# A change to a kernel

A Trainium2 kernel in Tile. Each change is traced through the code before it is run; then its result is given, and at the end why.

## The reference

~~~python
import jax, jax.numpy as jnp
from jax import lax
import numpy as np
D_MODEL = 1024
BATCH = 1
SEQ = 512
DEPTH = 1
CHUNK = 64
Q_BLOCK = 128
N_META = 16
SB_HEADS = 8
SB_HEAD_DIM = 64
GLA_HEADS = 4
GLA_HEAD_DK = 128
GLA_HEAD_DV = 256
GATE_RANK = 16
GATE_TAU = 16.0
D_FF = 2816
CONV_W = 3
N_BRANCHES = 2
EPS = 1e-6
SB_WIDTH = SB_HEADS * SB_HEAD_DIM
GLA_K_WIDTH = GLA_HEADS * GLA_HEAD_DK
GLA_V_WIDTH = GLA_HEADS * GLA_HEAD_DV
IN_WIDTHS = (SB_WIDTH, SB_WIDTH, SB_WIDTH, GLA_K_WIDTH, GLA_K_WIDTH, GLA_V_WIDTH, GLA_V_WIDTH, GATE_RANK, N_BRANCHES * D_MODEL)
IN_TOTAL = 3 * SB_WIDTH + 2 * GLA_K_WIDTH + 2 * GLA_V_WIDTH + GATE_RANK + N_BRANCHES * D_MODEL
kernel_name = "hybrid_stickbreak_gla_convffn_block"
def _rmsnorm(x, g):
    xf = x.astype(jnp.float32)
    y = xf * lax.rsqrt(jnp.mean(xf * xf, axis=-1, keepdims=True) + EPS)
    return (y * g.astype(jnp.float32)).astype(x.dtype)
def _split_cols(a, widths):
    outs, start = [], 0
    for w in widths:
        outs.append(a[..., start:start + w])
        start += w
    return outs
def _heads(a, n_heads):
    b, l, _ = a.shape
    return a.reshape(b, l, n_heads, -1).transpose(0, 2, 1, 3)
def _stick_breaking(q, k, v):
    b, h, lp, dh = q.shape
    nb = lp // Q_BLOCK
    scale = dh ** -0.5
    kpos = jnp.arange(lp)
    qb = q.reshape(b, h, nb, Q_BLOCK, dh).transpose(2, 0, 1, 3, 4)
    def block(args):
        qi, i = args
        z = jnp.einsum('bhqd,bhkd->bhqk', qi, k).astype(jnp.float32) * scale
        qpos = i * Q_BLOCK + jnp.arange(Q_BLOCK)
        strict = kpos[None, :] < qpos[:, None]
        u = jnp.where(strict, jax.nn.log_sigmoid(-z), 0.0)
        tail = lax.cumsum(u, axis=3, reverse=True) - u
        w = jnp.where(strict, jnp.exp(jax.nn.log_sigmoid(z) + tail), 0.0)
        return jnp.einsum('bhqk,bhkd->bhqd', w.astype(v.dtype), v)
    out = lax.map(block, (qb, jnp.arange(nb)))
    return out.transpose(1, 2, 0, 3, 4).reshape(b, h, lp, dh)
def _gla(q, k, v, g):
    b, h, lp, dk = q.shape
    dv = v.shape[-1]
    nc = lp // CHUNK
    def to_chunks(a):
        return a.reshape(b, h, nc, CHUNK, a.shape[-1]).transpose(2, 0, 1, 3, 4)
    qc, kc, vc, gc = to_chunks(q), to_chunks(k), to_chunks(v), to_chunks(g)
    causal = jnp.tril(jnp.ones((CHUNK, CHUNK), dtype=bool))
    def step(state, inp):
        qi, ki, vi, gi = inp
        cum = jnp.cumsum(gi, axis=2)
        diff = cum[:, :, :, None, :] - cum[:, :, None, :, :]
        decay = jnp.exp(jnp.where(causal[None, None, :, :, None], diff, -jnp.inf))
        att = jnp.einsum('bhtd,bhsd,bhtsd->bhts', qi, ki, decay)
        o = jnp.einsum('bhts,bhsv->bhtv', att, vi) + jnp.einsum('bhtd,bhdv->bhtv', qi * jnp.exp(cum), state)
        last = cum[:, :, -1:, :]
        state = jnp.exp(last[:, :, 0, :])[..., None] * state + jnp.einsum('bhsd,bhsv->bhdv', ki * jnp.exp(last - cum), vi)
        return state, o
    state0 = jnp.zeros((b, h, dk, dv), jnp.float32)
    _, oc = lax.scan(step, state0, (qc, kc, vc, gc))
    return oc.transpose(1, 2, 0, 3, 4).reshape(b, h, lp, dv)
def _causal_dwconv(a, w, bias):
    a_p = jnp.pad(a, ((0, 0), (CONV_W - 1, 0), (0, 0)))
    y = lax.conv_general_dilated(a_p, w[:, None, :].astype(a.dtype), window_strides=(1,), padding='VALID',
                                 dimension_numbers=('NWC', 'WIO', 'NWC'), feature_group_count=a.shape[-1])
    return y + bias.astype(a.dtype)
def setup_inputs(seed: int = 0) -> dict:
    key = jax.random.key(seed)
    ks = jax.random.split(key, 20)
    f32 = jnp.float32
    def nrm(k, shape, scale):
        return jax.random.normal(k, shape, f32) * scale
    def gain(k, n):
        return 1.0 + 0.02 * jax.random.normal(k, (DEPTH, n), f32)
    return {
        "x": nrm(ks[0], (BATCH, SEQ, D_MODEL), 1.0),
        "meta_tokens": nrm(ks[1], (N_META, D_MODEL), 1.0),
        "norm_mix_pre": gain(ks[2], D_MODEL),
        "w_in": nrm(ks[3], (DEPTH, D_MODEL, IN_TOTAL), D_MODEL ** -0.5),
        "w_gk_up": nrm(ks[4], (DEPTH, GATE_RANK, GLA_K_WIDTH), GATE_RANK ** -0.5),
        "b_gk": nrm(ks[5], (DEPTH, GLA_K_WIDTH), 0.1),
        "gla_head_norm": gain(ks[6], GLA_HEAD_DV),
        "w_sb_out": nrm(ks[7], (DEPTH, SB_WIDTH, D_MODEL), SB_WIDTH ** -0.5),
        "w_gla_out": nrm(ks[8], (DEPTH, GLA_V_WIDTH, D_MODEL), GLA_V_WIDTH ** -0.5),
        "w_o": nrm(ks[9], (DEPTH, D_MODEL, D_MODEL), D_MODEL ** -0.5),
        "norm_mix_post": gain(ks[10], D_MODEL),
        "norm_ffn_pre": gain(ks[11], D_MODEL),
        "w_ffn_up": nrm(ks[12], (DEPTH, D_MODEL, D_FF), D_MODEL ** -0.5),
        "w_ffn_gate": nrm(ks[13], (DEPTH, D_MODEL, D_FF), D_MODEL ** -0.5),
        "conv_w": nrm(ks[14], (DEPTH, CONV_W, D_FF), CONV_W ** -0.5),
        "conv_b": nrm(ks[15], (DEPTH, D_FF), 0.02),
        "w_ffn_down": nrm(ks[16], (DEPTH, D_FF, D_MODEL), D_FF ** -0.5),
        "norm_ffn_post": gain(ks[17], D_MODEL),
    }
def reference(x, meta_tokens, norm_mix_pre, w_in, w_gk_up, b_gk, gla_head_norm, w_sb_out, w_gla_out, w_o,
              norm_mix_post, norm_ffn_pre, w_ffn_up, w_ffn_gate, conv_w, conv_b, w_ffn_down, norm_ffn_post):
    b, s, _ = x.shape
    L = s + N_META
    Lp = -(-L // Q_BLOCK) * Q_BLOCK
    meta = jnp.broadcast_to(meta_tokens[None].astype(x.dtype), (b, N_META, D_MODEL))
    h = jnp.concatenate([meta, x], axis=1)
    for l in range(DEPTH):
        hn = _rmsnorm(h, norm_mix_pre[l])
        hn_p = jnp.pad(hn, ((0, 0), (0, Lp - L), (0, 0)))
        proj = hn_p @ w_in[l]
        sb_q, sb_k, sb_v, g_q, g_k, g_v, g_r, g_lr, merge = _split_cols(proj, IN_WIDTHS)
        sb = _stick_breaking(_heads(sb_q, SB_HEADS), _heads(sb_k, SB_HEADS), _heads(sb_v, SB_HEADS))
        sb = sb.transpose(0, 2, 1, 3).reshape(b, Lp, SB_WIDTH)[:, :L]
        glog = jax.nn.log_sigmoid((g_lr @ w_gk_up[l] + b_gk[l]).astype(jnp.float32)) / GATE_TAU
        gq = _heads(g_q, GLA_HEADS).astype(jnp.float32) * (GLA_HEAD_DK ** -0.5)
        gk = _heads(g_k, GLA_HEADS).astype(jnp.float32)
        gv = _heads(g_v, GLA_HEADS).astype(jnp.float32)
        o = _gla(gq, gk, gv, _heads(glog, GLA_HEADS))
        o = _rmsnorm(o, gla_head_norm[l])
        o = o.transpose(0, 2, 1, 3).reshape(b, Lp, GLA_V_WIDTH)[:, :L].astype(h.dtype)
        o = o * jax.nn.silu(g_r[:, :L])
        gates = jax.nn.sigmoid(merge[:, :L])
        gate_sb, gate_gla = gates[..., :D_MODEL], gates[..., D_MODEL:]
        mix = (gate_sb * (sb @ w_sb_out[l]) + gate_gla * (o @ w_gla_out[l])) @ w_o[l]
        h = h + _rmsnorm(mix, norm_mix_post[l])
        hn = _rmsnorm(h, norm_ffn_pre[l])
        up = hn @ w_ffn_up[l]
        act = jax.nn.gelu(_causal_dwconv(up, conv_w[l], conv_b[l]), approximate=True)
        ffn = (act * (hn @ w_ffn_gate[l])) @ w_ffn_down[l]
        h = h + _rmsnorm(ffn, norm_ffn_post[l])
    return h[:, N_META:]
_drawn_inputs = setup_inputs
def setup_inputs(seed=0):
    import zlib
    import numpy as np
    out = dict(_drawn_inputs(seed))
    spreads = {}
    factors = {'gla_head_norm': 4.892,
     'norm_mix_post': 3.547,
     'norm_ffn_pre': 3.407,
     'conv_b': 4.79,
     'norm_ffn_post': 4.973}
    for name, (base, spread) in spreads.items():
        noise = np.random.default_rng([zlib.crc32(name.encode()), seed]).standard_normal(out[name].shape)
        drawn = base * np.exp(spread * noise) if base else spread * noise
        out[name] = __import__('jax').numpy.asarray(drawn.astype(out[name].dtype))
    for name, factor in factors.items():
        out[name] = (out[name] * factor).astype(out[name].dtype)
    return out
~~~

## The kernel

This version passes the check below. Parts that the changes do not touch are left out, as marked.

~~~python
import math
from contextlib import ExitStack
import concourse.bass as bass
import concourse.tile as tile
from concourse import mybir
from concourse.masks import make_identity
from concourse._compat import with_exitstack
F32 = mybir.dt.float32
F32R = mybir.dt.float32r
I32 = mybir.dt.int32
AF = mybir.ActivationFunctionType
ALU = mybir.AluOpType
PSUM = bass.MemoryType.PSUM
P = 128
D = 1024
KT = D // P
NM = 16
SEQ = 512
T = NM + SEQ
SPLIT = 272
T0 = 14
TQ = T - T0
ALL = ((0, SPLIT), (SPLIT, T))
LATE = ((T0, SPLIT), (SPLIT, T))
OUTS = ((0, SPLIT - T0), (SPLIT - T0, TQ))
FFNS = ((0, 256), (256, TQ))
SBH, SBD = 8, 64
GH, GK, GV = 4, 128, 256
RANK = 16
FF = 2816
FT = FF // P
EPS = 1e-6
SET_LN_EXP = 6
C_SBQ, C_SBK, C_SBV = 0, 512, 1024
C_GQ, C_GK, C_GV, C_GR, C_LR = 1536, 2048, 2560, 3584, 4608
C_MSB, C_MGLA = 4624, 5648
CHUNKS = [(0, 128), (128, 128), (256, 128), (384, 128), (512, 16)]
WARM = 6
EASY = 4
GA = 3
CUT = 12
WIDE, LEVELS = (64, 32), (16, 8, 4, 2, 1)
@with_exitstack
def block_kernel(ctx: ExitStack, tc: tile.TileContext, x, meta_tokens, norm_mix_pre, w_in, w_gk_up, b_gk,
# ... lines 45 to 53 left out
    psm = ctx.enter_context(tc.tile_pool(name="psm", bufs=2, space=PSUM))
    pss = ctx.enter_context(tc.tile_pool(name="pss", bufs=2, space=PSUM))
    cst = ctx.enter_context(tc.tile_pool(name="cst", bufs=1))
    wp = ctx.enter_context(tc.tile_pool(name="wp", bufs=3))
    def mmt(name):
        return psm.tile([P, 1024], F32, tag="mm", name=name)
    def pst(name, tag="s"):
        return pss.tile([P, 512], F32, tag=tag, name=name)
    def f32(ap):
        return ap.bitcast(F32)
    def load_w(src, nk, name, hi_out=None, lo_out=None, lo_eng=pool, into=None):
        ncol = src.shape[-1]
        raw = wp.tile([P, nk, ncol], F32, tag="raw", name=f"raw_{name}")
        sp.dma_start(raw, src)
        if hi_out is None:
            hi_out = (into or wp).tile([P, nk, ncol], F32R, tag="wh", name=f"wh_{name}", bufs=2)
            lo_out = (into or wp).tile([P, nk, ncol], F32R, tag="wl", name=f"wl_{name}", bufs=2)
        act.copy(hi_out, raw)
        lo_eng.tensor_tensor(out=lo_out, in0=raw, in1=f32(hi_out), op=ALU.subtract)
        return hi_out, lo_out
    def cols(w, c0, n=P):
        return w[:, c0 : c0 + n].rearrange("(k p) m -> p k m", p=P)
    def wrows(w, k0, nk, c0, c1):
        return w[k0 * P : (k0 + nk) * P, c0:c1].rearrange("(k p) m -> p k m", p=P)
    def proj(w, xh, xl, segs, name, apart=False):
        wh, wl = w
        nk, m = wh.shape[1], wh.shape[2]
        (l0, l1), (_, l2) = segs
        pt = mmt(f"pt_{name}")
        segs = [(pt[:m, 512 - l1 + l0 : 512], l0, l1), (pt[:m, 512 : 512 + l2 - l1], l1, l2)]
        steps = [(k, a, b) for k in range(nk) for a, b in ((wh, xh), (wh, xl), (wl, xh))]
        for grp in ([[s] for s in segs] if apart else [segs]):
            for n, (k, a, b) in enumerate(steps):
                for dst, lo, hi in grp:
                    pe.matmul(dst, a[:, k, :], b[:, k, lo:hi], start=n == 0, stop=n == len(steps) - 1)
        return pt[:m, 512 - l1 + l0 : 512 + l2 - l1]
    last_exp = [None]
    def rstd_of(pl, ss, n, name, between=None):
        shp = list(ss.shape)
        r0 = pl.tile(shp, F32, tag=f"rs_r{shp[1]}", name=f"r0_{name}")
        act.activation(r0, ss, AF.Ln, scale=1.0 / n, bias=epst[: shp[0]])
        last_exp[0] = act.activation(r0, r0, AF.Exp, scale=-0.5)
        v = pl.tile(shp, F32, tag=f"rs_v{shp[1]}", name=f"v_{name}")
# ... lines 97 to 99 left out
        a = pl.tile(shp, F32, tag=f"rs_a{shp[1]}", name=f"a_{name}")
# ... lines 101 to 106 left out
        return a
    def split(hi, lo, src):
        act.copy(hi, src)
        dve.tensor_tensor(out=lo, in0=src, in1=f32(hi), op=ALU.subtract)
    def split_v(hi, lo, src):
        dve.tensor_copy(hi, src)
        dve.tensor_tensor(out=lo, in0=src, in1=f32(hi), op=ALU.subtract)
    def tables(n):
        return act.add_instruction(mybir.InstLoadActFuncSet(
            act_func_set_id=n, name=nc.get_next_instruction_name(), engine=mybir.EngineType.Activation, ins=[], outs=[]))
    def sigmoid(pl, x, m, nm, bufs=1, tag="lse", out=None):
        e = pl.tile(list(x.shape), F32, tag=tag, name=f"lse{nm}", bufs=bufs)
# ... lines 119 to 130 left out
    epst = cst.tile([P, 1], F32, name="epst")
    dve.memset(epst, EPS)
    tables(SET_LN_EXP)
    ident = cst.tile([P, P], F32, name="ident")
    make_identity(nc, ident)
    p00 = ExitStack()
    p0c = p00.enter_context(tc.tile_pool(name="p0c", bufs=1, side="right"))
    tri = cst.tile([P, P], F32R, name="tri")
    neg1 = cst.tile([P, P], F32R, name="neg1")
    ucum = cst.tile([P, P], F32, name="ucum")
    tmpc = p0c.tile([P, P], F32, name="tmpc")
    pool.memset(tmpc, -1.0)
    pool.tensor_copy(neg1, tmpc)
    pool.affine_select(out=tmpc, in_=tmpc, compare_op=ALU.is_ge, fill=0.0, base=0, pattern=[[-1, P]], channel_multiplier=1)
    pool.tensor_copy(tri, tmpc)
    pool.memset(ucum, 1.0 / 16.0)
    pool.affine_select(out=ucum, in_=ucum, compare_op=ALU.is_ge, fill=0.0, base=0, pattern=[[1, P]], channel_multiplier=-1)
    ghT = cst.tile([P, 2], F32, name="ghT")
    cw = cst.tile([P, 4, FT], F32, name="cw")
    p1 = ExitStack()
    ph = p1.enter_context(tc.tile_pool(name="ph", bufs=1))
    hnh = ph.tile([P, KT, T], F32R, name="hnh")
    hnl = ph.tile([P, KT, T], F32R, name="hnl")
    gT = cst.tile([P, KT], F32, name="gT")
    g1T = cst.tile([P, KT], F32, name="g1T")
    g2T = cst.tile([P, KT], F32, name="g2T")
    mT = cst.tile([P, NM - T0, KT], F32, name="mT")
    last_yg = [None]
    last_hi = [None]
    def split_g(pl, hi, lo, src, g, nm, lo_eng=dve):
        y = pl.tile([P, *src.shape[1:]], F32, tag="yg", name=f"yg{nm}", bufs=4)
        last_yg[0] = dve.tensor_tensor(out=y, in0=src, in1=g.unsqueeze(2).broadcast_to(list(src.shape)), op=ALU.mult)
        last_hi[0] = act.copy(hi, y)
        return lo_eng.tensor_tensor(out=lo, in0=y, in1=f32(hi), op=ALU.subtract)
    def diagonal(pl, r, n, nm):
        d = pl.tile([P, P], F32, tag="dr", name=f"dr{nm}", bufs=2)
        dve.tensor_scalar(out=d[:n, :n], in0=ident[:n, :n], scalar1=r, scalar2=None, op0=ALU.mult)
        return d[:n, :n]
    with tc.tile_pool(name="p0", bufs=2, side="right") as p0:
        xts = {i: p0.tile([P, D], F32, name=f"xt{i}", bufs=1) for i in range(1, 5)}
        xm = p0.tile([P, P], F32, name="xm", bufs=1)
        g8 = p0.tile([KT, P], F32, name="g8", bufs=1)
# ... lines 173 to 176 left out
        def warm(n, nm):
            tp = pst(f"warm{nm}", "z")
            for _ in range(n):
                pe.matmul(tp[:, :P], ident, ident, start=True, stop=True)
        warm(10, 0)
        tp = pst("g")
        pe.transpose(tp[:, :KT], g8, ident[:KT, :KT])
        act.copy(gT, tp[:, :KT])
        same = p0.tile([P, P], F32, name="same", bufs=1)
        pool.memset(same, 1.0)
        sv = same.rearrange("p (t k) -> p t k", k=KT)
        pool.affine_select(out=sv, in_=sv, compare_op=ALU.is_ge, fill=0.0, base=0, pattern=[[-KT, NM], [0, KT]], channel_multiplier=1)
        sel = pool.affine_select(out=sv, in_=sv, compare_op=ALU.is_ge, fill=0.0, base=KT - 1, pattern=[[KT, NM], [0, KT]], channel_multiplier=-1)
        def stats(i, after=None):
            xt = xts.get(i, xm)
            junk = p0.tile([P, D], F32, tag="junk", name=f"junk{i}", bufs=1)
            ss = p0.tile([P, 1], F32, tag="ss", name=f"ss{i}")
            with tc.issue_after(after.ins) if after else ExitStack():
                act.activation(junk[:, : xt.shape[1]], xt, AF.Square, accum_out=ss)
            if not i:
                tp = pst("ssm")
                pe.matmul(tp[:, :1], same, ss, start=True, stop=True)
                ss = tp[:, :1]
            return diagonal(p0, rstd_of(p0, ss, D, f"in{i}"), P, f"in{i}")
        def turned(i, dr):
            if not i:
                tp = pst("tpm")
                last_tp[0] = pe.matmul(tp[:, :P], xm, dr, start=True, stop=True)
                split_g(p0, hnh[:, :, :NM], hnl[:, :, :NM], tp[:, :P].rearrange("p (t k) -> p k t", k=KT), gT, "m")
                return
            t = slice(NM + (i - 1) * P, NM + i * P)
            for b in range(2):
                tp = pst(f"tp{i}_{b}", "sz"[i % 2])
                for k in range(4):
                    c = (4 * b + k) * P
                    last_tp[0] = pe.matmul(tp[:, k * P : (k + 1) * P], xts[i][:, c : c + P], dr, start=True, stop=True)
                ks = slice(4 * b, 4 * b + 4)
                low = split_g(p0, hnh[:, ks, t], hnl[:, ks, t], tp.rearrange("p (k t) -> p k t", k=4), gT[:, ks], f"{i}_{b}", LO[i][b])
            return low
        last_tp = [None]
        LO = {1: (pool, pool), 2: (dve, pool), 3: (dve, pool), 4: (dve, pool)}
# ... lines 218 to 236 left out
        cr = p0.tile([FT, 4, P], F32, name="cr", bufs=1)
# ... lines 238 to 240 left out
        for t, src in ((ghT, gla_head_norm[0]), (g1T, norm_mix_post[0]), (g2T, norm_ffn_pre[0]), (mT, meta_tokens[T0:, :])):
            n = src.shape[0] // P if len(src.shape) == 1 else src.shape[0] * KT
            r = p0.tile([n, P], F32, name=f"small{len(small)}", bufs=1)
            sp.dma_start(r, src.rearrange("(k p) -> k p" if len(src.shape) == 1 else "t (k p) -> (t k) p", p=P))
            small.append((t, r, n))
        with tc.issue_after(last_tp[0].ins):
            tp = pst("cwt")
            for r in range(4):
                pe.transpose(tp[:, r * FT : (r + 1) * FT], cr[:, r, :], ident[:FT, :FT])
            o = 4 * FT
            for t, r, n in small:
                pe.transpose(tp[:, o : o + n], r, ident[:n, :n])
                o += n
        act.copy(cw, tp[:, : 4 * FT].rearrange("p (r m) -> p r m", r=4))
        o = 4 * FT
        for t, r, n in small:
            src = tp[:, o : o + n]
            dve.tensor_copy(t, src.rearrange("p (t k) -> p t k", k=KT) if t is mT else src)
            o += n
    p00.close()
    p2 = ExitStack()
    po_ = p2.enter_context(tc.tile_pool(name="po_", bufs=1, side="right"))
    oh = po_.tile([P, 8, TQ], F32R, name="oh")
    ol = po_.tile([P, 8, TQ], F32R, name="ol")
    pst_ = p2.enter_context(tc.tile_pool(name="stg", bufs=1, side="right"))
    def sb_proj(j):
        r = []
        for nm, c0 in (("k", C_SBK), ("q", C_SBQ), ("v", C_SBV)):
            t = pst_.tile([P, T], F32, tag=nm, name=f"raw_{nm}{j}")
            act.copy(t, proj(load_w(cols(w_in, c0 + j * P), KT, f"s{nm}{j}"), hnh, hnl, ALL, f"s{nm}{j}"))
            r.append(t)
        return r
    with ExitStack() as pgs:
        pgc = pgs.enter_context(tc.tile_pool(name="pgc", bufs=1))
        mk = {}
        mkd = pgc.tile([P, T], F32, name="mkd")
        for h in LEVELS:
            with tc.issue_after(low4.ins) if h < EASY else ExitStack():
                m = pgc.tile([P, 264], F32, name=f"mk{h}")
                pool.memset(m, 1.0)
                v3 = m[:, :64].rearrange("p (b i) -> p b i", i=h)
                pool.affine_select(out=v3, in_=v3, compare_op=ALU.is_ge, fill=0.0, base=0,
                                   pattern=[[-2 * h, 64 // h], [0, h]], channel_multiplier=1)
                pool.affine_select(out=v3, in_=v3, compare_op=ALU.is_ge, fill=0.0, base=h - 1,
                                   pattern=[[2 * h, 64 // h], [0, h]], channel_multiplier=-1)
                if h <= 8:
                    vt = m[:, 256:264].rearrange("p (b i) -> p b i", i=h)
                    pool.affine_select(out=vt, in_=vt, compare_op=ALU.is_ge, fill=0.0, base=-112,
                                       pattern=[[-2 * h, 8 // h], [0, h]], channel_multiplier=1)
                    pool.affine_select(out=vt, in_=vt, compare_op=ALU.is_ge, fill=0.0, base=112 + h - 1,
                                       pattern=[[2 * h, 8 // h], [0, h]], channel_multiplier=-1)
                with tc.issue_after(last_yg[0].ins):
                    dve.tensor_copy(m[:, 64:256].rearrange("p (c t) -> p c t", c=3), m[:, :64].unsqueeze(1).broadcast_to([P, 3, 64]))
                mk[h] = m
        with ExitStack():
            pool.memset(mkd, 1.0)
            pool.affine_select(out=mkd[:, 512:], in_=mkd[:, 512:], compare_op=ALU.is_equal, fill=0.0, base=-112,
                               pattern=[[-1, 16]], channel_multiplier=1)
        with tc.issue_after(last_yg[0].ins):
            dve.tensor_copy(mkd[:, :512].rearrange("p (c t) -> p c t", c=4), ident.unsqueeze(1).broadcast_to([P, 4, P]))
        G = pgc.tile([P, 5, 512], F32, name="G")
        with tc.tile_pool(name="plr", bufs=2) as plr:
            wst = plr.tile([P, KT, 48], F32R, name="wst", bufs=1)
            pool.memset(f32(wst), 0.0)
            rlr = plr.tile([P, KT, RANK], F32, name="rlr", bufs=1)
# ... lines 306 to 310 left out
            wg = plr.tile([P, 512], F32R, name="wg", bufs=1)
            pool.memset(f32(wg), 0.0)
            rwg = plr.tile([RANK, 512], F32, name="rwg", bufs=1)
# ... lines 314 to 318 left out
            bbc = plr.tile([P, 512], F32, name="bbc", bufs=1)
            sp.dma_start(bbc, b_gk[0].partition_broadcast(P))
            gst = plr.tile([P, T], F32R, name="gst", bufs=1)
            pool.memset(f32(gst), 0.0)
            for lo, hi in ALL:
                lr = pst(f"lr{lo}", "z")[:, : hi - lo]
                for k in range(KT):
                    for b, xx in enumerate((hnh, hnl)):
                        pe.matmul(lr[:48], wst[:, k, :], xx[:, k, lo:hi], start=k == 0 and b == 0, stop=k == KT - 1 and b == 1)
                act.copy(gst[0:RANK, lo:hi], lr[0:RANK])
                act.copy(gst[64 : 64 + RANK, lo:hi], lr[0:RANK])
                act.copy(gst[96 : 96 + RANK, lo:hi], lr[32 : 32 + RANK])
                dve.tensor_tensor(out=gst[32 : 32 + RANK, lo:hi], in0=lr[0:RANK], in1=f32(gst[0:RANK, lo:hi]), op=ALU.subtract)
            for c, (t, n) in enumerate(CHUNKS):
                pc = pst(f"pg{c}", "sz"[c % 2])
                pe.matmul(pc[:n], gst[:, t : t + n], wg, start=True, stop=True)
                X = plr.tile([P, 512], F32, tag="X", name=f"X{c}", bufs=5)
                dve.tensor_tensor(out=X[:n], in0=pc[:n], in1=bbc[:n], op=ALU.add)
                e = plr.tile([P, 512], F32, tag="e", name=f"e{c}", bufs=5)
# ... lines 338 to 341 left out
        def gla_proj(h):
            r = []
            for nm, c0, sc in (("k", C_GK + h * P, 1.0), ("q", C_GQ + h * P, GK ** -0.5)):
                w = first[nm] if h == 0 else load_w(cols(w_in, c0), KT, f"g{nm}{h}")
                pt = proj(w, hnh, hnl, ALL, f"g{nm}{h}", apart=h == 0)
                t = pgc.tile([P, T], F32, tag=f"g{nm}", name=f"g{nm}{h}", bufs=2)
                act.mul(t, pt, sc)
                r.append(t)
            vT = pgc.tile([P, 2, T], F32, tag="gv", name=f"gv{h}", bufs=2)
            for u in range(2):
                pt = proj(load_w(cols(w_in, C_GV + (2 * h + u) * P), KT, f"gv{h}_{u}", lo_eng=pool if h or u else dve), hnh, hnl, ALL, f"gv{h}_{u}")
                act.copy(vT[:, u, :], pt)
            return (*r, vT)
        pg = pgs.enter_context(tc.tile_pool(name="pg", bufs=1))
        kts = [pg.tile([P, T], F32, name=f"kt{i}") for i in range(2)]
        for kt in kts:
            pool.memset(kt, 0.0)
        def gla(h, k, q, vT):
            pt = mmt(f"cum{h}")
            for c, (t, n) in enumerate(CHUNKS):
                pe.matmul(pt[:, t : t + n], G[:n, c, h * P : (h + 1) * P], ucum[:n, :n], start=True, stop=True)
            cum = pg.tile([P, T], F32, tag="cum", name=f"cum{h}", bufs=1)
            act.copy(cum, pt[:, :T])
            attT = pg.tile([P, T], F32, tag="attT", name=f"attT{h}", bufs=1)
            pool.memset(attT, 0.0)
            def factors(lv, n, kt):
                nb = n // (2 * lv)
                cv = cum[:, :n].rearrange("p (b l) -> p b l", l=2 * lv)
                Dt = pg.tile([P, T], F32, tag="D", name=f"D{h}_{lv}", bufs=2)
# ... lines 371 to 374 left out
                qt = pg.tile([P, 264], F32, tag="qt", name=f"qt{h}_{lv}", bufs=2)
                kv = k[:, :n].rearrange("p (b l) -> p b l", l=2 * lv)
                qv = q[:, :n].rearrange("p (b l) -> p b l", l=2 * lv)
                ktv = kt[:, :n].rearrange("p (b l) -> p b l", l=2 * lv)
                qtv = qt[:, : n // 2].rearrange("p (b l) -> p b l", l=lv)
                dve.tensor_tensor(out=ktv[:, :, :lv], in0=kv[:, :, :lv], in1=dv[:, :, :lv], op=ALU.mult)
                dve.tensor_tensor(out=qtv, in0=qv[:, :, lv:], in1=dv[:, :, lv:], op=ALU.mult)
                return qt
            av = attT[:, :512].rearrange("p (c t) -> p c t", c=4)
            for lv in WIDE:
                kt = kts[lv == 32]
                qt = factors(lv, 512, kt)
                pl = pst(f"pl{h}_{lv}", "z")
                for b in range(4 * 64 // lv):
                    c, r = divmod(b * lv, 64)
                    pe.matmul(pl[2 * r : 2 * r + lv, c * lv : c * lv + lv], kt[:, 2 * lv * b : 2 * lv * b + lv],
                              qt[:, b * lv : b * lv + lv], start=True, stop=True, skip_group_check=True)
                for r in range(0, 128, 2 * lv):
                    act.copy(av[r : r + lv, :, r + lv : r + 2 * lv], pl[r : r + lv, : 4 * lv].rearrange("p (c t) -> p c t", c=4))
            for i, lv in enumerate(LEVELS):
                n = 512 if lv >= 16 else T
                kt = kts[i % 2]
                qt = factors(lv, n, kt)
                pl = pst(f"pl{h}_{lv}", "z")
                for c in range(4):
                    pe.matmul(pl[:, c * 64 : c * 64 + 64], kt[:, c * P : (c + 1) * P], qt[:, c * 64 : c * 64 + 64], start=True, stop=True)
                if n == T:
                    pe.matmul(pl[:, 256:264], kt[:, 400:528], qt[:, 256:264], start=True, stop=True)
                dve.copy_predicated(attT[:, :n].rearrange("p (b l) -> p b l", l=2 * lv)[:, :, lv:],
                                    mk[lv][:, : n // 2].rearrange("p (b l) -> p b l", l=lv).bitcast(I32),
                                    pl[:, : n // 2].rearrange("p (b l) -> p b l", l=lv))
            pt = mmt(f"dg{h}")
            for c, (t, n) in enumerate(CHUNKS):
                s0 = t if n == P else T - P
                pe.matmul(pt[:, t : t + n], k[:, s0 : s0 + P], q[:, t : t + n], start=True, stop=True)
            dve.copy_predicated(attT, mkd.bitcast(I32), pt[:, :T])
            ah = pg.tile([P, T], F32R, tag="ah", name=f"ah{h}", bufs=1)
            al = pg.tile([P, T], F32R, tag="al", name=f"al{h}", bufs=1)
            split(ah, al, attT)
            vh = pg.tile([P, 5, GV], F32R, tag="vh", name=f"vh{h}", bufs=1)
            vl = pg.tile([P, 5, GV], F32R, tag="vl", name=f"vl{h}", bufs=1)
            for c0, ncs in ((0, 2), (2, 2), (4, 1)):
                tp = pst(f"vt{h}_{c0}")
                for c in range(ncs):
                    t = CHUNKS[c0 + c][0] if c0 + c < 4 else T - P
                    for u in range(2):
                        pe.transpose(tp[:, (2 * c + u) * P : (2 * c + u + 1) * P], vT[:, u, t : t + P], ident)
                tv = tp[:, : ncs * GV].rearrange("p (c v) -> p c v", c=ncs)
                split(vh[:, c0 : c0 + ncs, :], vl[:, c0 : c0 + ncs, :], tv)
            eq = pg.tile([P, T], F32, tag="D", name=f"eq{h}", bufs=2)
            act.activation(eq[:, P:], cum[:, P:], AF.Exp)
            dve.tensor_tensor(out=eq[:, P:], in0=eq[:, P:], in1=q[:, P:], op=ALU.mult)
            qh = pg.tile([P, T - P], F32R, tag="qh", name=f"qh{h}", bufs=1)
            ql = pg.tile([P, T - P], F32R, tag="ql", name=f"ql{h}", bufs=1)
            split(qh, ql, eq[:, P:])
            el = pg.tile([P, 4], F32, tag="el", name=f"el{h}", bufs=2)
            cc = cum[:, :512].rearrange("p (c t) -> p c t", c=4)
            act.activation(el.unsqueeze(2), cc[:, :, P - 1 : P], AF.Exp)
            kd = pg.tile([P, T], F32, tag="D", name=f"kd{h}", bufs=2)
# ... lines 434 to 438 left out
            for c in range(4):
                pe.transpose(tp[:, c * P : (c + 1) * P], kd[:, c * P : (c + 1) * P], ident)
            kh = pg.tile([P, 512], F32R, tag="kh", name=f"kh{h}", bufs=1)
            kl = pg.tile([P, 512], F32R, tag="kl", name=f"kl{h}", bufs=1)
            split(kh, kl, tp)
            ob = pg.tile([P, 5, GV], F32, tag="ob", name=f"ob{h}", bufs=1)
            ss = pg.tile([P, 5], F32, tag="ss", name=f"gss{h}", bufs=2)
            dve.memset(ss, 1.0)
            junk = pg.tile([P, GV], F32, tag="gj", name=f"gj{h}", bufs=1)
            S = None
            for c, (t, n) in enumerate(CHUNKS):
                po = pst(f"po{h}_{c}")
                ops = [(ah[:, t : t + n], vh[:, c, :]), (ah[:, t : t + n], vl[:, c, :]), (al[:, t : t + n], vh[:, c, :])]
                if c:
                    a, b = qh[:, t - P : t - P + n], ql[:, t - P : t - P + n]
                    ops += [(a, Sh), (a, Sl), (b, Sh)]
                for i, (a, b) in enumerate(ops):
                    pe.matmul(po[:n, :GV], a, b, start=i == 0, stop=i == len(ops) - 1)
                act.activation(junk[:n], po[:n, :GV], AF.Square, accum_out=ss[:n, c : c + 1])
                dve.tensor_copy(ob[:n, c, :], po[:n, :GV])
                if c < 4:
                    pu = pst(f"pu{h}_{c}", "z")
                    a, b = kh[:, c * P : (c + 1) * P], kl[:, c * P : (c + 1) * P]
                    for i, (aa, bb) in enumerate(((a, vh), (a, vl), (b, vh))):
                        pe.matmul(pu[:, :GV], aa, bb[:, c, :], start=i == 0, stop=i == 2)
                    Sn = pg.tile([P, GV], F32, tag="S", name=f"S{h}_{c}", bufs=2)
                    if c == 0:
                        dve.tensor_copy(Sn, pu[:, :GV])
                    else:
                        dve.scalar_tensor_tensor(out=Sn, in0=S, scalar=el[:, c : c + 1], in1=pu[:, :GV], op0=ALU.mult, op1=ALU.add)
                    S = Sn
                    Sh = pg.tile([P, GV], F32R, tag="Sh", name=f"Sh{h}_{c}", bufs=2)
                    Sl = pg.tile([P, GV], F32R, tag="Sl", name=f"Sl{h}_{c}", bufs=2)
                    split_v(Sh, Sl, S)
            r = rstd_of(pg, ss, GV, f"o{h}")
            sr = pg.tile([P, 2, TQ], F32, tag="sr", name=f"sr{h}", bufs=2)
            for u in (2 * h, 2 * h + 1):
# ... lines 476 to 480 left out
            for c0, ncs in ((0, 2), (2, 2), (4, 1)):
                tp = pst(f"ot{h}_{c0}")
                for c in range(ncs):
                    t, n = CHUNKS[c0 + c]
                    dr = diagonal(pg, r[:n, c0 + c : c0 + c + 1], n, f"o{h}_{c0 + c}")
                    for u in range(2):
                        pe.matmul(tp[:, (2 * u + c) * P : (2 * u + c) * P + n], ob[:n, c0 + c, u * P : (u + 1) * P], dr, start=True, stop=True)
                t, e = CHUNKS[c0][0], CHUNKS[c0 + ncs - 1][0] + CHUNKS[c0 + ncs - 1][1]
                lo = max(t, T0)
                d = (slice(None), slice(2 * h, 2 * h + 2), slice(lo - T0, e - T0))
                g = pg.tile([P, 2, 256], F32, tag="gated", name=f"gated{h}_{c0}", bufs=1)[:, :, : e - lo]
                dve.tensor_tensor(out=g, in0=tp.rearrange("p (u t) -> p u t", u=2)[:, :, lo - t : e - t], in1=sr[:, :, lo - T0 : e - T0], op=ALU.mult)
                split(oh[d], ol[d], g)
        kqv = gla_proj(0)
        for h in range(GH):
            gla(h, *kqv)
            kqv = gla_proj(h + 1) if h + 1 < GH else sb_proj(0)
    pm = p1.enter_context(tc.tile_pool(name="pm", bufs=1))
    sbh = pm.tile([P, 4, T], F32R, name="sbh")
    sbl = pm.tile([P, 4, T], F32R, name="sbl")
    tg = pm.tile([P, 8, TQ], F32, name="tg")
    with tc.tile_pool(name="pa", bufs=1) as pa:
        def sb_parts(j, k, q, v):
            ks = pa.tile([P, 2, T], F32R, tag="ks", name=f"ks{j}")
            qh = pa.tile([P, 2, T], F32R, tag="qh", name=f"qh{j}")
            ql = pa.tile([P, 2, T], F32R, tag="ql", name=f"ql{j}")
            sc = SBD ** -0.5
            for hd in range(2):
                o, n = slice(64 * hd, 64 * hd + 64), slice(64 - 64 * hd, 128 - 64 * hd)
                act.copy(ks[o, hd, :], k[o])
                dve.tensor_tensor(out=ks[n, hd, :], in0=k[o], in1=f32(ks[o, hd, :]), op=ALU.subtract)
# ... lines 512 to 515 left out
            vs = pa.tile([P, 5, 2, P], F32R, tag="vs", name=f"vs{j}")
            for c0, ncs, rows in ((0, 4, P), (4, 1, 16)):
                tp = pst(f"svt{j}_{c0}")
                for c in range(ncs):
                    pe.transpose(tp[:rows, c * P : (c + 1) * P], v[:, (c0 + c) * P : (c0 + c) * P + rows], ident)
                tv = tp[:rows, : ncs * P].rearrange("p (c h d) -> p c h d", c=ncs, h=2)
                split(vs[:rows, c0 : c0 + ncs, :, 0:64], vs[:rows, c0 : c0 + ncs, :, 64:128], tv)
            return ks, qh, ql, vs
        def logits(dst, w, hd, ks, qs, st):
            for i in range(2):
                pe.matmul(dst, w[0][:, hd, ks], w[1 + i][:, hd, qs], start=st and i == 0, stop=False, skip_group_check=True)
        def softplus(z, n, rows, nm, i):
            e = pa.tile([P, 512], F32, tag="e", name=f"e{nm}", bufs=2)
            act.activation(e[:rows, :n], z, AF.Abs)
            act.activation(e[:rows, :n], e[:rows, :n], AF.Exp, scale=-1.0)
            act.activation(e[:rows, :n], e[:rows, :n], AF.Ln, bias=1.0)
            v = pa.tile([P, 512], F32, tag="v", name=f"v{nm}", bufs=2)
            dve.scalar_tensor_tensor(out=v[:rows, :n], in0=z, scalar=0.0, in1=e[:rows, :n], op0=ALU.max, op1=ALU.add)
            return v
        def strict(ap, base, pattern):
            pool.affine_select(out=ap, in_=ap, compare_op=ALU.is_ge, fill=0.0, base=base, pattern=pattern, channel_multiplier=-1)
        def parts(src, tag, nm, rows, n, shape, bufs=1):
            hi = pa.tile(shape, F32R, tag=tag + "h", name=f"{tag}h{nm}", bufs=bufs)
            lo = pa.tile(shape, F32R, tag=tag + "l", name=f"{tag}l{nm}", bufs=bufs)
            split_v(hi[:rows, :n], lo[:rows, :n], src)
            return hi, lo
        def two(dst, lhs, hl, c1):
            for i in range(2):
                pe.matmul(dst, lhs, hl[i][c1], start=False, stop=False, skip_group_check=True)
        def weights(z, rows, n, nm, masks, tag, bufs, later=()):
            w = pa.tile([P, 512], F32, tag="w", name=f"w{nm}", bufs=2)
            act.activation(w[:rows, :n], z, AF.Exp)
            masks(w)
            for c, f in later:
                dve.tensor_tensor(out=w[:rows, c], in0=w[:rows, c], in1=f, op=ALU.mult)
            return parts(w[:rows, :n], tag, nm, rows, n, [P, n], bufs)
        def passed(nm, vp, rows, n, cs, tag):
            s = pst(f"s{nm}")[:, :n]
            for i in range(2):
                pe.matmul(s, neg1[:rows, :], vp[i][:rows, cs], start=i == 0, stop=i == 1)
            e = pa.tile([P, n], F32, tag=f"E{tag}", name=f"E{nm}")
            act.activation(e, s, AF.Exp)
            return e
        def sb(j, ks, qh, ql, vs):
            qk = (ks, qh, ql)
            S = slice
            o32 = pa.tile([P, T], F32, tag="o32", name=f"o32_{j}")
# ... lines 563 to 581 left out
            def mask3(w):
                w = w[:, :288].rearrange("p (h t) -> p h t", h=2)
                strict(w[:, :, :P], -1, [[0, 2], [1, P]])
                dve.tensor_tensor(out=w[:, :, P:], in0=w[:, :, P:], in1=e4, op=ALU.mult)
# ... lines 586 to 592 left out
            def add_halves(hd, src, t0, n):
                lo = pa.tile([64, 512], F32, tag="lo", name=f"lo{j}_{hd}_{t0}")
                act.copy(lo[:, :n], src[64:128])
                dve.tensor_tensor(out=o32[64 * hd : 64 * hd + 64, t0 : t0 + n], in0=src[0:64], in1=lo[:, :n], op=ALU.add)
            for hd in range(2):
                add_halves(hd, pm16[:, 16 * hd : 16 * hd + 16], 0, 16)
# ... lines 599 to 630 left out
        def gated_gla(j):
            pt = proj(load_w(cols(w_in, C_MGLA + j * P), KT, f"mg{j}"), hnh, hnl, LATE, f"mg{j}")
            e = sigmoid(pa, pt, tg[:, j, :], f"g{j}")
            pt = proj(load_w(cols(w_gla_out, j * P), 8, f"go{j}"), oh, ol, OUTS, f"go{j}")
            dve.tensor_tensor(out=tg[:, j, :], in0=pt, in1=e, op=ALU.mult)
# ... lines 636 to 644 left out
        pe_ = p2.enter_context(tc.tile_pool(name="pe_", bufs=1, side="right"))
        gates, mh, ml = {}, {}, {}
        def gate_sb(j):
            gates[j] = pe_.tile([P, TQ], F32, tag=f"mh{j}", name=f"gate{j}")
            m = pe_.tile([P, TQ], F32, tag=f"ml{j}", name=f"min{j}")
            pt = proj(load_w(cols(w_in, C_MSB + j * P), KT, f"ms{j}"), hnh, hnl, LATE, f"ms{j}")
            sigmoid(pe_, pt, m, f"s{j}", 2, out=gates[j])
        for j in range(8):
            gate_sb(j)
    pr = p2.enter_context(tc.tile_pool(name="pr", bufs=1, side="right"))
    woh = pr.tile([P, 8, 512], F32R, name="woh")
    wol = pr.tile([P, 8, 512], F32R, name="wol")
    mst = pr.tile([P, 8, 34], F32R, name="mst")
    pool.memset(f32(mst), 0.0)
    for j in range(8):
        e = pr.tile([P, TQ], F32, tag="e", name=f"mix{j}", bufs=2)
        pt = proj(load_w(cols(w_sb_out, j * P), 4, f"so{j}"), sbh, sbl, LATE, f"so{j}")
        dve.tensor_tensor(out=e, in0=pt, in1=gates[j], op=ALU.mult)
        dve.tensor_tensor(out=e, in0=e, in1=tg[:, j, :], op=ALU.add)
        mh[j] = pe_.tile([P, TQ], F32R, tag=f"mh{j}", name=f"mh{j}")
        ml[j] = pe_.tile([P, TQ], F32R, tag=f"ml{j}", name=f"ml{j}")
# ... lines 666 to 671 left out
    pf = ctx.enter_context(tc.tile_pool(name="pf", bufs=1))
    hb = pf.tile([P, 4, D], F32, name="hb")
    p3 = ExitStack()
    pn = p3.enter_context(tc.tile_pool(name="pn", bufs=1))
    h2h = pn.tile([P, KT, TQ], F32R, name="h2h")
    h2l = pn.tile([P, KT, TQ], F32R, name="h2l")
    wx = p3.enter_context(tc.tile_pool(name="wx", bufs=1))
    with tc.tile_pool(name="pw", bufs=1) as pw:
        g1bc = pw.tile([P, D], F32, name="g1bc")
        act.dma_start(g1bc, norm_mix_post[0].partition_broadcast(P))
        xr = pw.tile([P, 4, D], F32, name="xr")
        act.dma_start(xr, x.rearrange("(i p) d -> p i d", p=P))
        sq = pw.tile([P, 5, 2], F32, name="sq")
        sq2 = pw.tile([P, 5, 2], F32, name="sq2")
        def gained(i, pt, hf):
            c = slice(hf * 512, hf * 512 + 512)
            junk = pw.tile([P, 512], F32, tag="junk", name=f"wj{i}_{hf}")
            act.activation(junk, pt, AF.Square, accum_out=sq[:, i, hf : hf + 1])
            dve.tensor_tensor(out=hb[:, i - 1, c], in0=pt, in1=g1bc[:, c], op=ALU.mult)
        def whole(i, sq, nm):
            ss = pw.tile([P, 1], F32, tag="ss", name=f"{nm}{i}", bufs=2)
            dve.tensor_tensor(out=ss, in0=sq[:, i, 0:1], in1=sq[:, i, 1:2], op=ALU.add)
            return rstd_of(pw, ss, D, f"{nm}{i}")
        last_ht = {}
        def normed(i):
            t, h, xi = slice((i - 1) * P, i * P), hb[:, i - 1, :], xr[:, i - 1, :]
            r = whole(i, sq, "mix")
            for hf in range(2):
                c = slice(hf * 512, hf * 512 + 512)
                dve.scalar_tensor_tensor(out=h[:, c], in0=h[:, c], scalar=r, in1=xi[:, c], op0=ALU.mult, op1=ALU.add)
                junk = pw.tile([P, 512], F32, tag="junk", name=f"wk{i}_{hf}")
# ... lines 703 to 711 left out
        def mini(pa, pb):
            nt = NM - T0
            mx = pw.tile([34, D], F32, name="mx")
# ... lines 715 to 721 left out
            def rstd(src, nm):
                s = pw.tile([P, KT, nt], F32, tag="msq", name=f"msq{nm}")
                act.activation(s, src, AF.Square)
                tp = pst(f"ms{nm}")
                yield
                pe.matmul(tp[:, : nt * KT], ones, s.rearrange("p k t -> p (k t)"), start=True, stop=True)
                ss = pw.tile([P, nt], F32, tag="mss", name=f"mss{nm}")
                dve.tensor_reduce(out=ss, in_=tp[:, : nt * KT].rearrange("p (k t) -> p t k", t=nt), op=ALU.add, axis=mybir.AxisListType.X)
                return rstd_of(pw, ss, D, nm).unsqueeze(1).broadcast_to([P, KT, nt])
            h = pw.tile([P, KT, nt], F32, name="hm")
# ... lines 732 to 734 left out
            g = pw.tile([P, KT, nt], F32, name="hmg")
# ... lines 736 to 739 left out
        both = pw.tile([34, NM - T0], F32, name="both")
        dve.tensor_tensor(out=both, in0=ident[:34, 0:2], in1=ident[:34, 32:34], op=ALU.add)
        ones = pw.tile([P, P], F32, name="ones")
# ... lines 743 to 757 left out
        def second(i):
            if i:
                t = (i - 1) * P + NM - T0
                ops = [(m[k][:, t : t + P], w[:, k, :]) for k in range(8) for m, w in ((mh, woh), (mh, wol), (ml, woh))]
            else:
                ops = [(mst[:, k, :], w[:, k, :]) for k in range(8) for w in (woh, wol)]
            pt = pst(f"wob{i}", "z")
            for q, (a, b) in enumerate(ops):
                after = last_ht[1 if q < CUT else 2].ins if i == 4 else None
                with tc.issue_after(after) if after else ExitStack():
                    last_mm[0] = pe.matmul(pt[: P if i else 34], a, b, start=q == 0, stop=q == len(ops) - 1)
            return pt
# ... lines 770 to 787 left out
    pq = ctx.enter_context(tc.tile_pool(name="pq", bufs=1, side="right"))
    fh = pq.tile([P, FT, SEQ], F32R, name="fh")
    fl = pq.tile([P, FT, SEQ], F32R, name="fl")
    with tc.tile_pool(name="pu", bufs=2) as pu:
        for m in range(FT):
            pt = proj(load_w(cols(w_up, m * P), KT, f"up{m}", into=wx if m % 2 else None), h2h, h2l, FFNS, f"up{m}", apart=m < 2)
            y = pu.tile([P, SEQ], F32, tag="y", name=f"cy{m}")
# ... lines 795 to 813 left out
    with tc.tile_pool(name="pd", bufs=1) as pd:
        QC = 256
        wdh = pd.tile([P, FT, QC], F32R, name="wdh")
        wdl = pd.tile([P, FT, QC], F32R, name="wdl")
        pos = [mmt("d01"), mmt("d23")]
        p4 = [pst(f"dq{i}", "sz"[i % 2]) for i in range(4)]
        ssq = pd.tile([P, 4, 3], F32, name="ssq")
        def down(c0, ncol, dsts):
            step = 1024 // ncol
            for k0 in range(0, FT, step):
                nk = min(step, FT - k0)
                wh, wl = load_w(w_down[k0 * P : (k0 + nk) * P, c0 : c0 + ncol].rearrange("(k p) m -> p k m", p=P), nk, f"d{c0}_{k0}")
                for kk in range(nk):
                    k = k0 + kk
                    for i in range(4):
                        t = slice(i * P, i * P + P)
                        for q, (a, b) in enumerate(((fh, wh), (fh, wl), (fl, wh))):
                            pe.matmul(dsts[i], a[:, k, t], b[:, kk, :], start=k == 0 and q == 0, stop=k == FT - 1 and q == 2)
        g3bc = pd.tile([P, D], F32, name="g3bc")
        act.dma_start(g3bc, norm_ffn_post[0].partition_broadcast(P))
        junk = pd.tile([P, 512], F32, name="dj")
        yb = pd.tile([P, 4, D], F32, name="yb")
        def gain3(i, src, c0):
            n = src.shape[-1]
            dve.tensor_tensor(out=yb[:, i, c0 : c0 + n], in0=src, in1=g3bc[:, c0 : c0 + n], op=ALU.mult)
        def square(i, src, q):
            act.activation(junk[:, : src.shape[-1]], src, AF.Square, accum_out=ssq[:, i, q : q + 1])
# ... lines 841 to 853 left out
        pl = [mmt("e0"), pst("e1"), mmt("e2"), pst("e3", "z")]
        for i in range(4):
# ... lines 856 to 861 left out
            s1 = pd.tile([P, 1], F32, tag="s1", name=f"s1_{i}", bufs=2)
# ... lines 863 to 868 left out
_INS = ["x", "meta_tokens", "norm_mix_pre", "w_in", "w_gk_up", "b_gk", "gla_head_norm", "w_sb_out", "w_gla_out", "w_o",
        "norm_mix_post", "norm_ffn_pre", "w_ffn_up", "w_ffn_gate", "conv_w", "conv_b", "w_ffn_down", "norm_ffn_post"]
_OUTS = [((1, SEQ, D), "float32")]
def kernel(**inputs):
# ... lines 873 to 878 left out
    for name in _INS:
        a = _np.ascontiguousarray(inputs[name])
        arrays[f"in_{name}_dram"] = a
        args.append(nc.dram_tensor(f"in_{name}_dram", a.shape, mybir.dt.from_np(a.dtype), kind="ExternalInput").ap())
    for i, (shape, dtype) in enumerate(_OUTS):
        args.append(nc.dram_tensor(f"out_{i}_dram", shape, mybir.dt.from_np(_np.dtype(dtype)), kind="ExternalOutput").ap())
# ... lines 885 to 889 left out
~~~

## The check

Each version is built for the chip and then run in the instruction-level simulator with its race detector on. The run must end, and the outputs must be finite and agree with the reference within bounds. A version can fail by a data race, a semaphore race, a deadlock, NaN or inf, wrong values, a read of memory that it has not written, or a refusal by the build. The simulator fills memory that was never written with NaN and refuses most reads of bytes that still belong to an earlier tile. Tile gives a tile its slot at its first write; tiles of one tag take their slots in the order in which the code first writes them, while other ready work may be reordered; a deadlock over slots is found when the kernel is built. The race detector takes semaphore waits and drains, with what follows from them, as order. Queue order serves between TensorE's matmuls and transposes, except in the row-tile case below; on another engine it does not order a compute instruction's write after an earlier compute instruction's read, whatever the distance. It also counts as data races, when nothing orders them, two engines on one PSUM bank and 32-partition quadrant, reads included; two matmuls from different row tiles of one tiling mode into one bank and quadrant; and two Pool instructions in which different Q7 cores both read or both write the same 16 partitions, the cores being counted from each operand's start partition. A wait on an engine's compute instruction covers its earlier compute instructions. Most reads of SBUF or PSUM bytes last written under another tensor's name are refused, padding included.

## Change 1, to the kernel above

~~~diff
--- before.py
+++ after.py
@@ -287,14 +287,14 @@
                     vt = m[:, 256:264].rearrange("p (b i) -> p b i", i=h)
                     pool.affine_select(out=vt, in_=vt, compare_op=ALU.is_ge, fill=0.0, base=-112,
                                        pattern=[[-2 * h, 8 // h], [0, h]], channel_multiplier=1)
-                    pool.affine_select(out=vt, in_=vt, compare_op=ALU.is_ge, fill=0.0, base=112 + h - 1,
+                    pool.affine_select(out=vt, in_=vt, compare_op=ALU.is_ge, fill=0.0, base=h - 1,
                                        pattern=[[2 * h, 8 // h], [0, h]], channel_multiplier=-1)
                 with tc.issue_after(last_yg[0].ins):
                     dve.tensor_copy(m[:, 64:256].rearrange("p (c t) -> p c t", c=3), m[:, :64].unsqueeze(1).broadcast_to([P, 3, 64]))
                 mk[h] = m
         with ExitStack():
             pool.memset(mkd, 1.0)
-            pool.affine_select(out=mkd[:, 512:], in_=mkd[:, 512:], compare_op=ALU.is_equal, fill=0.0, base=-112,
+            pool.affine_select(out=mkd[:, 512:], in_=mkd[:, 512:], compare_op=ALU.is_equal, fill=0.0, base=0,
                                pattern=[[-1, 16]], channel_multiplier=1)
         with tc.issue_after(last_yg[0].ins):
             dve.tensor_copy(mkd[:, :512].rearrange("p (c t) -> p c t", c=4), ident.unsqueeze(1).broadcast_to([P, 4, P]))
@@ -399,15 +399,17 @@
                 for c in range(4):
                     pe.matmul(pl[:, c * 64 : c * 64 + 64], kt[:, c * P : (c + 1) * P], qt[:, c * 64 : c * 64 + 64], start=True, stop=True)
                 if n == T:
-                    pe.matmul(pl[:, 256:264], kt[:, 400:528], qt[:, 256:264], start=True, stop=True)
-                dve.copy_predicated(attT[:, :n].rearrange("p (b l) -> p b l", l=2 * lv)[:, :, lv:],
-                                    mk[lv][:, : n // 2].rearrange("p (b l) -> p b l", l=lv).bitcast(I32),
-                                    pl[:, : n // 2].rearrange("p (b l) -> p b l", l=lv))
+                    pe.matmul(pl[:16, 256:264], kt[:, 512:T], qt[:, 256:264], start=True, stop=True)
+                for rows, lo, hi in ((P, 0, 512), (16, 512, n)):
+                    if lo < hi:
+                        dve.copy_predicated(attT[:rows, lo:hi].rearrange("p (b l) -> p b l", l=2 * lv)[:, :, lv:],
+                                            mk[lv][:rows, lo // 2 : hi // 2].rearrange("p (b l) -> p b l", l=lv).bitcast(I32),
+                                            pl[:rows, lo // 2 : hi // 2].rearrange("p (b l) -> p b l", l=lv))
             pt = mmt(f"dg{h}")
             for c, (t, n) in enumerate(CHUNKS):
-                s0 = t if n == P else T - P
-                pe.matmul(pt[:, t : t + n], k[:, s0 : s0 + P], q[:, t : t + n], start=True, stop=True)
-            dve.copy_predicated(attT, mkd.bitcast(I32), pt[:, :T])
+                pe.matmul(pt[:n, t : t + n], k[:, t : t + n], q[:, t : t + n], start=True, stop=True)
+            for rows, c in ((P, slice(0, 512)), (16, slice(512, T))):
+                dve.copy_predicated(attT[:rows, c], mkd[:rows, c].bitcast(I32), pt[:rows, c])
             ah = pg.tile([P, T], F32R, tag="ah", name=f"ah{h}", bufs=1)
             al = pg.tile([P, T], F32R, tag="al", name=f"al{h}", bufs=1)
             split(ah, al, attT)
@@ -415,12 +417,13 @@
             vl = pg.tile([P, 5, GV], F32R, tag="vl", name=f"vl{h}", bufs=1)
             for c0, ncs in ((0, 2), (2, 2), (4, 1)):
                 tp = pst(f"vt{h}_{c0}")
+                n = CHUNKS[c0][1]
                 for c in range(ncs):
-                    t = CHUNKS[c0 + c][0] if c0 + c < 4 else T - P
+                    t = CHUNKS[c0 + c][0]
                     for u in range(2):
-                        pe.transpose(tp[:, (2 * c + u) * P : (2 * c + u + 1) * P], vT[:, u, t : t + P], ident)
-                tv = tp[:, : ncs * GV].rearrange("p (c v) -> p c v", c=ncs)
-                split(vh[:, c0 : c0 + ncs, :], vl[:, c0 : c0 + ncs, :], tv)
+                        pe.transpose(tp[:n, (2 * c + u) * P : (2 * c + u + 1) * P], vT[:, u, t : t + n], ident)
+                tv = tp[:n, : ncs * GV].rearrange("p (c v) -> p c v", c=ncs)
+                split(vh[:n, c0 : c0 + ncs, :], vl[:n, c0 : c0 + ncs, :], tv)
             eq = pg.tile([P, T], F32, tag="D", name=f"eq{h}", bufs=2)
             act.activation(eq[:, P:], cum[:, P:], AF.Exp)
             dve.tensor_tensor(out=eq[:, P:], in0=eq[:, P:], in1=q[:, P:], op=ALU.mult)
@@ -448,7 +451,7 @@
             S = None
             for c, (t, n) in enumerate(CHUNKS):
                 po = pst(f"po{h}_{c}")
-                ops = [(ah[:, t : t + n], vh[:, c, :]), (ah[:, t : t + n], vl[:, c, :]), (al[:, t : t + n], vh[:, c, :])]
+                ops = [(a[:n, t : t + n], b[:n, c, :]) for a, b in ((ah, vh), (ah, vl), (al, vh))]
                 if c:
                     a, b = qh[:, t - P : t - P + n], ql[:, t - P : t - P + n]
                     ops += [(a, Sh), (a, Sl), (b, Sh)]
~~~

### Trace

1. The hunks, in diff order.
- Level masks `mk{h}`, columns 256:264, h = 8, 4, 2, 1: the second `affine_select` changes base from `112 + h - 1` to `h - 1`. The first select is a context line and keeps `base=-112`.
- `mkd[:, 512:]`: the `is_equal` base goes from -112 to 0.
- Level loop: the tail matmul writes `pl[:16, 256:264]` from `kt[:, 512:T]`; one `copy_predicated` becomes two, over ([P], 0:512) and ([16], 512:n).
- Diagonal: `pt[:n, t:t+n]` from `k[:, t:t+n]`; two predicated copies.
- V transposes: out `tp[:n, ...]` from `vT[:, u, t:t+n]`; the split covers `[:n]` of `vh`, `vl` (tags "vh", "vl", one slot each).
- Output matmuls: the attention operands are cut to `[:n]`, so K = 16 for c = 4.
No pool tag, tile size or slot count changes.

2. The intended layout. Before, key row p of the last chunk was token 400 + p, so tokens 512..527 lay on rows 112..127. After, `kt[:, 512:T]` puts key token 512 + p on row p, 0..15. All five users must agree: masks, `kt`, `k`, `vT`, and the `ah`/`al` slice. Each is tested below.

3. Level masks, evaluated by hand. `vt` is viewed as (b, i), with b over 8 // h blocks and i over h columns.
- First select, `base=-112, pattern=[[-2 * h, 8 // h], [0, h]], channel_multiplier=1`: keep where p - 112 - 2h·b >= 0, that is p >= 112 + 2h·b.
- Second select, `base=h - 1`, pattern +2h, multiplier -1: keep where h - 1 + 2h·b - p >= 0, that is p <= 2h·b + h - 1.
- h = 8: b = 0 only; p >= 112 and p <= 7. Empty.
- h = 4: b = 0 gives p >= 112 and p <= 3; b = 1 gives p >= 120 and p <= 11. Empty.
- h = 2: b = 3 gives p >= 124 and p <= 13. Empty.
- h = 1: b = 0 gives p >= 112 and p <= 0; b = 7 gives p >= 126 and p <= 14. Empty.
The fill is 0.0, so columns 256:264 are zero on all partitions at every level that uses them. With the old base of `112 + h - 1`, h = 8 gave 112..119, which was the key half of the block; the two bounds belonged together. Does any later line refill these columns? The DVE copy writes only `m[:, 64:256]`, and nothing else printed writes `mk`.

4. Consequence in the level loop. Trips: lv = 16 has n = 512, so the (16, 512, 512) entry fails `lo < hi` and is skipped, and no tail matmul runs. lv = 8: n = 528, and the second copy is `attT[:16, 512:528]` viewed [16, 1, 16], upper half [16, 1, 8]; mask `[:16, 256:264]` is [16, 1, 8]; data is the same shape. lv = 1: [16, 8, 1] on all three. The shapes agree, so the instructions build. The mask is zero on rows 0..15, so no element is copied. `pool.memset(attT, 0.0)` therefore still rules the off-diagonal tail, where only the diagonal step can add anything.

5. Diagonal. `mkd[:, 512:]`: keep where p - i == 0, so rows 0..15 hold the identity. `pt[:16, 512:528]` gets k·q for tokens 512..527, and the copy moves only the diagonal. This piece is right. `attT[:16, 512:528]` ends as a diagonal matrix where the reference needs a full causal triangle: 120 of the 136 causal entries per head are missing. The two copies read `pt[:P, 0:512]` and `pt[:16, 512:528]`, both just written by TensorE; the untouched rows 16..127 of the second bank are not read.

6. Does anything else supply the missing terms? For c = 4 the output is att·v plus `(a, Sh), (a, Sl), (b, Sh)`. The state S comes from `pu` for c < 4 only, so it holds tokens 0..511. Keys 512..526 reach later queries only through `attT`. The loss stands.

7. Size of the loss. q is scaled by GK^-0.5 and k has 128 roughly unit components, so an attention entry is of order 1. The gate is log_sigmoid / 16, about -0.05 per token, so the memory is some twenty tokens. For query 527 the fifteen nearest earlier keys are dropped, a large share of its output. The head norm rescales but does not restore direction, and `gla_head_norm` (×4.892) and `norm_mix_post` (×3.547) keep this branch prominent. These queries are output rows 496..511, all returned except for none: T = 528 ends at row 511. Token 512 alone loses nothing inside the chunk, although the later convolution and projections use its own unaffected value.

8. Are there earlier failures elsewhere? Unwritten bytes: `vh[16:, 4, :]` and `vl[16:, 4, :]` are no longer written. Readers: `b[:n, c, :]` with n = 16 at c = 4, and `bb[:, c, :]` under `if c < 4`. Neither reads those rows. `split` at c0 = 4 reads `tp[:16, :256]`, and the transposes write exactly columns 0:128 and 128:256 of those rows. For c0 = 0 and 2, n = 128 covers the full tile. `split(ah, al, attT)` reads all of attT, which the memset wrote.

9. Operand rules. The transpose takes [128, 16] to [16, 128] in fp32, the form `svt` already uses with 16 rows. Matmul `ah[:16, 512:528]` with `vh[:16, 4, :]`: K = 16, M = 16, N = 256, both starting at partition 0, one bank. F32R with few rows raises no new dtype.

10. PSUM order. In `po{h}_4` three K = 16 matmuls precede three K = 128 ones. Would that be two row tiles? The conflict concerns different row tiles of one tiling mode; a short tile at row 0 and the full-height tile are different modes, and both start at row 0. `start` is on the first only, M = 16 throughout, so the same quadrant and columns carry has_written, and the rest accumulate, as the Trainium skill's PSUM page describes. In `pl`, the tail matmul's `start` clears quadrant 0's bits for the bank, but each column group there is a single finished matmul, so no partial sum is lost; that page says only bits are cleared, not data.

11. Engines. Two back-to-back DVE copies write disjoint columns of attT and read disjoint columns of `pl` or `pt`; Tile tracks both against the matmuls and against `split`. The Pool selects touch the same bytes on the same rows as before, so each core sees its own 16 partitions. The unprinted part of `factors` computes `Dt` from cum and is not touched by the diff; its printed output writes `kt` through 528 for n = T.

12. Weighing. The build, the slots, the ordering and the written bytes all hold on the printed lines. The one fault is certain on every schedule: the half-moved mask bound leaves p >= 112 against p <= 14 at most, an empty set, so the last 16 tokens lose their intra-chunk off-diagonal attention in all four heads. The values stay finite, since zeros replace the missing scores. The forecast is finite output that disagrees with the reference in the last rows.

Verdict before the run: it gives wrong values (chance of passing: 2 in 100).

### Result

The version gave wrong values.

~~~text
output 0 (1, 512, 1024): relative error 1.257e-01 (under 2e-2 is asked for); farthest at (0, 509, 465): -25.219636917114258 for -2.402421474456787
~~~

## Trying a fix

Step 3 found this fault: the first select on `vt` still has `base=-112`, so `mk8` to `mk1` are empty in columns 256:264. The relative error of 1.257e-01, farthest at output row 509, which is token 523, fits the last chunk's missing scores. The bound has to move to 0.

~~~diff
--- before.py
+++ after.py
@@ -286,5 +286,5 @@
                 if h <= 8:
                     vt = m[:, 256:264].rearrange("p (b i) -> p b i", i=h)
-                    pool.affine_select(out=vt, in_=vt, compare_op=ALU.is_ge, fill=0.0, base=-112,
+                    pool.affine_select(out=vt, in_=vt, compare_op=ALU.is_ge, fill=0.0, base=0,
                                        pattern=[[-2 * h, 8 // h], [0, h]], channel_multiplier=1)
                     pool.affine_select(out=vt, in_=vt, compare_op=ALU.is_ge, fill=0.0, base=h - 1,
~~~

With base 0 the two selects keep 2h·b <= p <= 2h·b + h - 1, the key half of each block on rows 0..15, which is where `kt[:, 512:T]` puts the keys. All 120 off-diagonal causal entries are then copied. Shapes, slots and engines stay as they were. What remains is a second fault hidden by the first, such as a race around the 16-row matmuls in `po` or `pl`; queue order and matching start partitions speak against it. Chance of passing: 88 in 100.

The patched version passed the check.

The run confirms that rebasing the first bound restores correct values, and that no second fault in the changed lines trips the check; the patched version was not run on a chip. The patch cures the fault, adds no order and gives up no part of the change. The cause says "row 509, which is token 523"; with `NM` = 16, row 509 is token 525, still in the last chunk. The printed lines show no other bound to mend.

## Why change 1 failed

The deciding rule comes from the code: each `affine_select` with `ALU.is_ge` keeps the elements where base plus the affine index sum is at least 0. Two selects in a row therefore keep an intersection, and here both bases have to carry the same row offset, negative in the lower bound and positive in the upper one. Before the change they carried -112 and 112, in step with `kt[:, 400:528]`. A chip would build the same empty masks and give the same wrong rows (not run).

The trace in hindsight. The forecast was right. Step 3 decided it; steps 4, 5 and 6 carried it to the copy, counted the missing entries and excluded the state as a source. Two wordings are loose and neither bears on the forecast: step 12 has the last 16 tokens lose entries, but token 512 has no earlier key in its chunk, so 15 do, as step 7 implies; and step 11 has `factors` write `kt` through 528, but it writes only the key half of each block, and column 527 keeps the zero of `pool.memset(kt, 0.0)`. Step 7's scale estimate was a guess. Step 11 rested in part on the left-out lines of `factors`. The patched version, which differs in one base, settles the doubts about the unwritten rows of `vh` and `vl`, the K = 16 matmuls before K = 128 ones, and operand legality, as far as the simulator goes.

To carry over. When a change moves data to other partitions, evaluate every `affine_select` bound that builds the matching mask, unchanged context lines included, and check that the bounds together keep exactly the intended elements on the new rows.
